# Two-layer transformer trunk: two attention kinds, gated convolution MLP, layer norm

A Trainium2 kernel in raw Bass, and a series of changes to it. Each change is traced through the code, then its result is given.

The sync engine streams weight chunks of two 128-row tiles by 512 columns into the four-slot ring `raw`. ACT writes each chunk's high part to `w_hi`, DVE writes the remainder to `w_lo`, and PE multiplies them into PSUM banks `2 * s` and `2 * s + 1`; `raw_in`, `high_ready`, `low_ready` and `chunks_used` order the ring. Token tiles are transposed by PE in `xt_turn` into banks 4 to 7 and evacuated by ACT and DVE into `xh` and `xl`. GpSimd builds the attention bias through DRAM, copies keys and values for each head group, and scales the residual `res`. Every order between engines is a hand-counted semaphore, and a loop's thresholds grow with its turn.

## The inputs

The reference program's inputs, by name, type and shape:

~~~text
x: float32 [1, 256, 2048]
a_w_qkv: float32 [1, 2048, 2560]
a_w_o: float32 [1, 2048, 2048]
a_sinks: float32 [1, 32]
rel_bias: float32 [32, 32]
b_w_qkvf: float32 [1, 2048, 6176]
b_f_bias: float32 [1, 32]
b_w_o: float32 [1, 2048, 2048]
ffn_w_up: float32 [2, 2048, 11264]
ffn_conv_w: float32 [2, 3, 11264]
ffn_conv_b: float32 [2, 11264]
ffn_w_down: float32 [2, 5632, 2048]
ln_g: float32 [2, 2, 2048]
ln_b: float32 [2, 2, 2048]
~~~

## The kernel

This version passes the check below. Parts that the changes do not touch are left out, as marked.

~~~python
import math
from contextlib import ExitStack
import concourse.bass as bass
from concourse import mybir
FP32 = mybir.dt.float32
F32R = mybir.dt.float32r
ALU = mybir.AluOpType
ACT = mybir.ActivationFunctionType
P = 128
D = 2048
SEQ = 256
MT = SEQ // P
DEPTH = 2
HD = 64
HEADS = D // HD
KV_HEADS = 4
BUCKETS = 32
MAX_DIST = 128
D_FF = 5632
COLS = 512
KT = D // P
FT = D_FF // P
HG = 8
GROUPS = HEADS // HG
UP_PAIRS = D_FF // COLS
OUT_GROUPS = D // COLS
RING = 4
AHEAD = 3
LOW_AHEAD = 2
ALPHA = (2 * DEPTH) ** 0.25
SCALE = HD ** -0.5
LN_EPS = 1e-5
GP_COLS = slice(3 * COLS, D)
MASKED = -3.0e38
SPAN = 3 * P
FIRST_STEP = 3
STEPS = HG + 3
KC = KT // 2
FC = FT // 2
CH_A_KV = 0
CH_A_Q = CH_A_KV + KC
CH_O = [CH_A_Q + GROUPS * KC]
CH_UP = [CH_O[0] + OUT_GROUPS * KC]
CH_DOWN = [CH_UP[0] + 2 * UP_PAIRS * KC]
CH_B = CH_DOWN[0] + OUT_GROUPS * FC
# ... lines 46 to 48 left out
CH_END = CH_DOWN[1] + OUT_GROUPS * FC
TURN_A_KV = 0
TURN_A_QT = 2
TURN_A_Q = 0
TURN_O = [(TURN_A_QT + GROUPS, TURN_A_Q + GROUPS)]
TURN_UP = [tuple(t + 2 for t in TURN_O[0])]
TURN_DOWN = [tuple(t + 2 * UP_PAIRS for t in TURN_UP[0])]
TURN_B = tuple(t + 2 for t in TURN_DOWN[0])
# ... lines 57 to 59 left out
TT_A = 0
TT_UP = [TT_A + 1 + GROUPS]
TT_B = TT_UP[0] + 2 * UP_PAIRS
TT_UP.append(TT_B + 2 * GROUPS)
LATE = KT - KT // GROUPS
OUT_DONE = 2 * KT - KT // GROUPS
WOVEN_OUT = [(i, k) for ks in (range(LATE), range(LATE, KT)) for i in range(2) for k in ks]
# ... lines 67 to 74 left out
    def link(self, ins):
        ins.then_inc(self.sem, 1)
        self.n += 1
        self.eng.wait_ge(self.sem, self.base + self.n)
    def enter(self, i, per):
        self.start, self.per = self.n + (self.base if isinstance(self.base, int) else 0), per
        self.base, self.n = i * per + self.start, 0
    def leave(self, turns):
        assert self.n == self.per, (self.n, self.per)
        self.base, self.n = self.start + turns * self.per, 0
def trunk(nc, x, a_w_qkv, a_w_o, a_sinks, rel_bias, b_w_qkvf, b_f_bias, b_w_o,
          ffn_w_up, ffn_conv_w, ffn_conv_b, ffn_w_down, ln_g, ln_b, out):
    ctx = ExitStack()
    with ctx:
        def sb(name, shape, dt=FP32, where=ctx):
            return where.enter_context(nc.sbuf_tensor(name, shape, dt))
        def sem(name):
            return ctx.enter_context(nc.semaphore(name))
# ... lines 93 to 146 left out
        ps = ctx.enter_context(nc.psum_tensor("ps", [P, 8, COLS], FP32))
        S_BANK, O_BANK, PT_BANK, X_BANK = 4, 6, 7, 4
        rel_dram = nc.dram_tensor("rel_by_distance", (HEADS, P, SPAN), FP32).ap()
        cum_dram = nc.dram_tensor("minus_cumulated_decay", (HEADS, SEQ), FP32).ap()
# ... lines 151 to 167 left out
        scores_used = sem("scores_used")
        probs_ready = sem("probs_ready")
        probsT_turned = sem("probsT_turned")
        probsT_ready = sem("probsT_ready")
        pv_done = sem("pv_done")
        o_ready = sem("o_ready")
        oT_turned = sem("oT_turned")
        oT_high = sem("oT_high")
        oT_low = sem("oT_low")
        rel_built = sem("rel_built")
        rel_out = sem("rel_out")
        bias_ready = sem("bias_ready")
        kv_ready = sem("kv_ready")
        conv_started = sem("conv_started")
        silu_done = sem("silu_done")
        prod_ready = sem("prod_ready")
        hid_high = sem("hid_high")
        hid_low = sem("hid_low")
        cw_ready = sem("cw_ready")
        var_ready = sem("var_ready")
# ... lines 188 to 206 left out
        out_done = sem("out_done")
        gp_in = sem("gp_in")
        dve_own = sem("dve_own")
        act_own = sem("act_own")
        gp_own = sem("gp_own")
        block = ctx.enter_context(nc.Block())
        def k_tiles(w):
            return w.rearrange("(k p) n -> p k n", p=P)
        def bank(s, m):
            return ps[:, 2 * s + m, :]
        @block.sync
        def _(sp):
            def load_input(i):
                sp.dma_start(res[:, :, i * COLS:(i + 1) * COLS],
                             x[0].rearrange("(m p) d -> p m d", p=P)[:, :, i * COLS:(i + 1) * COLS]).then_inc(res_in[i], 16)
            def repeat_bias(n):
                if n == 0:
                    sp.wait_ge(rel_built, 1)
                else:
                    sp.wait_ge(rel_out, 16 * n)
                heads = slice(n * HG, (n + 1) * HG)
                sp.dma_start(rel_dram[heads], reld[heads, :].unsqueeze(1).to_broadcast([HG, P, SPAN])).then_inc(rel_out, 16)
            def load_chunk(w, col, b4, loc, c):
                if not (isinstance(b4, int) and 4 * b4 + loc < RING):
                    sp.wait_ge(low_ready, b4 * 4 + (loc - RING + 1))
                sp.dma_start(raw[:, loc % RING], w[:, 2 * c:2 * c + 2, bass.ds(col, COLS)]).then_inc(raw_in[loc % RING], 16)
            def load_group(w, col, b4, loc0, chunks):
                for c in range(chunks):
                    load_chunk(w, col, b4, loc0 + c, c)
            wa = k_tiles(a_w_qkv[0])
            wb = k_tiles(b_w_qkvf[0])
            for c in range(KC):
                if c < 4:
                    load_input(c)
                load_chunk(wa, D, CH_A_KV // 4, c, c)
                if c == 3:
                    repeat_bias(0)
                if c == 7:
                    repeat_bias(1)
            for n in range(2):
                load_group(wa, n * COLS, n * (KC // 4) + CH_A_Q // 4, 0, KC)
                repeat_bias(n + 2)
            with sp.Fori(2, GROUPS) as n:
                load_group(wa, n * COLS, n * (KC // 4) + CH_A_Q // 4, 0, KC)
            for l in range(DEPTH):
                if l == 1:
                    with sp.Fori(0, GROUPS) as n:
                        for part in range(3):
                            load_group(wb, n * COLS + part * D, n * (3 * KC // 4) + CH_B // 4, part * KC, KC)
                wo = k_tiles((a_w_o if l == 0 else b_w_o)[0])
                for loc, (i, k) in enumerate(WOVEN_OUT[::2]):
                    load_chunk(wo, i * COLS, CH_O[l] // 4, loc, k // 2)
                for i in range(2, OUT_GROUPS):
                    load_group(wo, i * COLS, CH_O[l] // 4, i * KC, KC)
                wu = k_tiles(ffn_w_up[l])
                with sp.Fori(0, UP_PAIRS) as n:
                    for i in range(2):
                        load_group(wu, n * COLS + i * D_FF, n * (2 * KC // 4) + CH_UP[l] // 4, i * KC, KC)
# ... lines 265 to 269 left out
            for i in (0, 1, 3, 2):
                if i < 3:
                    sp.wait_ge(fin_ready, 2 * i + 2)
                else:
                    sp.wait_ge(fin_gp, 2)
                sp.dma_start(ov[:, :, i * COLS:(i + 1) * COLS], res[:, :, i * COLS:(i + 1) * COLS]).then_inc(out_done, 16)
            sp.wait_ge(out_done, 64)
        @block.gpsimd
        def _(gp):
            own = Links(gp, gp_own)
            own.link(gp.memset(ident[:, :], 0.0))
            gp.affine_select(out=ident[:, :], in_=ident[:, :], compare_op=ALU.not_equal, fill=1.0, base=0,
                             pattern=[[-1, P]], channel_multiplier=1).then_inc(ident_ready, 1)
            gp.dma_start(sinks[:, 0, :], a_sinks[0:1, :].to_broadcast([P, HEADS])).then_inc(gp_in, 16)
            gp.dma_start(relT[:, :], rel_bias.rearrange("b h -> h b"), allow_slow_non_contiguous=True).then_inc(gp_in, 16)
            own.link(gp.memset(reld[:, :], MASKED))
            gp.wait_ge(gp_in, 32)
            own.link(gp.tensor_scalar(sinks[:, 1, :], sinks[:, 0, :], -1.0, None, ALU.mult))
            for b in range(BUCKETS):
                ds_ = [d for d in range(P) if bucket(d) == b]
                lo, n = 2 * P - 1 - ds_[-1], len(ds_)
                last = gp.tensor_copy(reld[:, lo:lo + n], relT[:, b:b + 1].to_broadcast([HEADS, n]))
            own.link(last)
            gp.sem_inc(rel_built, 1)
            with gp.Fori(0, GROUPS) as n:
                own.enter(n, 0)
                gp.wait_ge(rel_out, n * 16 + 16)
                gp.wait_ge(scores_used, n * HG)
                off = n * (HG * P * SPAN)
                for lo, hi, at in ((P, SPAN, P - 1), (0, P, 2 * P - 1)):
                    gp.dma_start(bias[:, :, lo:hi], bass.AP(rel_dram.tensor, off + at, [[SPAN - 1, P], [P * SPAN, HG], [1, hi - lo]])).then_inc(gp_in, 16)
                gp.wait_ge(probs_ready, n * HG)
                gp.tensor_copy(sinkc[:, :, :], sinks[:, :, bass.ds(n * HG, HG)])
                gp.wait_ge(acc_free[0], 2 * (TURN_A_KV + 2))
                gp.wait_ge(scores_ready, n * HG)
                gp.tensor_copy(kT[:, 0:1, :], kTall[:, bass.ds(n, 1), :]).then_inc(kv_ready, 1)
                gp.wait_ge(pv_done, n * HG)
                gp.tensor_copy(vv[:, :, 0:HD], vall[:, :, bass.ds(n * HD, HD)]).then_inc(kv_ready, 1)
                gp.wait_ge(gp_in, n * 32 + 64)
                gp.wait_ge(kv_ready, n * 2 + 2)
                gp.sem_inc(bias_ready, 1)
                own.leave(GROUPS)
            gp_loads = 32 + 32 * GROUPS
            def scale_residual(l, s, count, loads):
                row_g, row_b = ln_g[l, s:s + 1, :], ln_b[l, s:s + 1, :]
                for i in range(4):
                    cols = slice(i * COLS, (i + 1) * COLS)
                    gp.dma_start(lnp[:, 0, :], row_g[:, cols].to_broadcast([P, COLS])).then_inc(gp_in, 16)
                    gp.dma_start(lnp[:, 1, :], row_b[:, cols].to_broadcast([P, COLS])).then_inc(gp_in, 16)
                    loads += 32
                    gp.wait_ge(gp_in, loads)
                    gp.wait_ge(xt_turned, KC * (count + 1) + 2 * (i + 1))
                    for m in range(MT):
                        last = gp.tensor_tensor(res[:, m, cols], res[:, m, cols], lnp[:, 0, :], ALU.mult)
                    own.link(last)
                    for m in range(MT):
                        last = gp.tensor_tensor(res[:, m, cols], res[:, m, cols], lnp[:, 1, :], ALU.add)
                    last.then_inc(res_ready, 1)
                    gp.wait_ge(res_ready, 4 * count + i + 1)
                return loads
# ... lines 330 to 336 left out
            conv_weights(0)
            gp.wait_ge(chunks_used, CH_B)
            gp.dma_start(wf[:, :, :], k_tiles(b_w_qkvf[0])[:, :, 3 * D:3 * D + HEADS]).then_inc(wf_in, 16)
            gp.dma_start(fbc[:, :], b_f_bias.rearrange("a h -> h a"), allow_slow_non_contiguous=True).then_inc(wf_in, 16)
            gp_loads = scale_residual(0, 1, 1, gp_loads)
            gp.wait_ge(cum_ready, 1)
            gp.dma_start(cum_dram, fs[8][:, :]).then_inc(gp_in, 16)
            gp_loads += 16
            gp.wait_ge(gp_in, gp_loads)
            gp.wait_ge(cumq_ready, 1)
            with gp.Fori(0, GROUPS) as n:
                own.enter(n, 2)
                gp.wait_ge(scores_used, n * HG + GROUPS * HG)
                off = n * (HG * SEQ)
                gp.dma_start(bias[:, :, P:SPAN], bass.AP(cum_dram.tensor, off, [[0, P], [SEQ, HG], [1, 2 * P]])).then_inc(gp_in, 16)
                gp.dma_start(bias[:, :, 0:P], bass.AP(cum_dram.tensor, off, [[0, P], [SEQ, HG], [1, P]])).then_inc(gp_in, 16)
                gp.wait_ge(gp_in, n * 32 + (gp_loads + 32))
                def add_query(a, m):
                    return gp.tensor_tensor(bias[:, :, a:a + P], bias[:, :, a:a + P],
# ... lines 356 to 367 left out
            conv_weights(1)
            gp.wait_ge(chunks_used, CH_DOWN[1])
            for i, src in enumerate((ln_g, ln_b)):
                gp.dma_start(lnfull[:, i, :], src[1, 1:2, :].to_broadcast([P, D])).then_inc(full_in, 16)
            gp.wait_ge(full_in, 32)
            for m in range(MT):
# ... lines 374 to 377 left out
        def _(act):
            def split(b4, loc):
                if isinstance(b4, int) and 4 * b4 + loc >= CH_END:
                    return
                act.wait_ge(raw_in[loc % RING], b4 * 16 + 16 * (loc // RING + 1))
                if not (isinstance(b4, int) and 4 * b4 + loc < RING):
                    act.wait_ge(chunks_used, b4 * 4 + (loc - RING + 1))
                act.activation(w_hi[:, loc % RING], raw[:, loc % RING], ACT.Copy).then_inc(high_ready, 1)
            def slots(b4, loc0, nk=KT):
                for k in range(nk):
                    if k == nk - 2:
                        split(b4, loc0 + k // 2 + AHEAD)
                    yield k
                    if k % 2 == 0 and k != nk - 2:
                        split(b4, loc0 + k // 2 + AHEAD)
            def split_run(b4, loc0, count):
                while loc0 % 4 and count:
                    split(b4, loc0)
                    loc0, count = loc0 + 1, count - 1
                if count >= 8:
                    with act.Fori(0, count // 4) as i:
                        for c in range(4):
                            split(i + (b4 + loc0 // 4), c)
                    loc0, count = loc0 + count // 4 * 4, count % 4
                for c in range(count):
                    split(b4, loc0 + c)
            def xt_evacuate(xi, l, s, g):
                if xi == 0:
                    act.wait_ge(xt_turned, g + 1)
                    src = ps[:, X_BANK + g % 4, :].rearrange("p (a t) -> p a t", a=2)
                else:
                    act.wait_ge(xt_full, KC * (xi - 1) + g + 1)
                    src = cg[:, 2 * (g % 2):2 * (g % 2) + 2, :]
                act.activation(xh[:, 2 * g:2 * g + 2, :], src, ACT.Copy).then_inc(xt_high, 1)
            def tok_copy(s, used, batch, scale=1.0):
                act.wait_ge(tok_turned, batch)
                act.wait_ge(chunks_used, used)
                act.activation(tok[:, 0, :], bank(s, 0), ACT.Copy, scale=scale).then_inc(acc_free[s], 1)
            def turned_copy(dst, s, batch):
# ... lines 417 to 458 left out
            def mixer_a():
                own_b4 = CH_A_KV // 4
                for k in slots(own_b4, 0):
                    if k % 2 == 0 and k // 2 + 2 < KC:
                        xt_evacuate(0, 0, 0, k // 2 + 2)
                for k in slots(CH_A_Q // 4, 0):
                    if k == 0:
                        act.wait_ge(chunks_used, CH_A_Q)
                        act.wait_ge(par_turned, 3)
                        act.activation(vall[:, 0, :], bank(0, 0)[:, KV_HEADS * HD:], ACT.Copy)
                        both = tok[:, 0, :].rearrange("p (h c d) -> p h c d", c=2, d=HD)
                        for c in range(2):
                            last = act.activation(both[:, :, c, :], bank(0, 0)[:, 0:KV_HEADS * HD].rearrange("p (h d) -> p h d", d=HD), ACT.Copy)
                        last.then_inc(acc_free[0], 1)
                    if k == 2:
                        turned_copy(kTall, 0, TT_A)
                def turn(n, b4, nk=KT):
                    tok_copy(1, n * KC + CH_A_Q, n + TT_A, SCALE)
                    for k in slots(b4, 0, nk):
                        if k == 2:
                            turned_copy(qT, 0, n + TT_A)
                        attention_slot(k, (n - 1) * HG, (n - 1) * 2, (n - 1) * 4, True)
                with act.Fori(0, GROUPS - 1) as i:
                    turn(i + 1, i * (KC // 4) + (CH_A_Q + KC) // 4)
                turn(GROUPS, CH_O[0] // 4, 2 * KT)
            def mixer_b():
                def turn(n, b4, first=False, nk=KT):
                    if not first:
                        act.wait_ge(pv_done, n * HG + (GROUPS - 1) * HG)
                        act.wait_ge(chunks_used, n * (3 * KC) + CH_B)
                        act.activation(vv[:, 0, :], bank(0, 0), ACT.Copy).then_inc(acc_free[0], 1)
                    for k in slots(b4, 0, nk):
# ... lines 491 to 526 left out
            def up_copy(l, n):
                tok_copy(1, n * (2 * KC) + (CH_UP[l] + 2 * KC), n * 2 + (TT_UP[l] + 1))
            def up_finish(k, l, n):
                if k in (3, 5):
                    conv(cu, 1, l, n, k - 3, hid_low, n + l * UP_PAIRS)
                if k == 11:
                    act.wait_ge(prod_ready, n + (l * UP_PAIRS + 1))
                    act.activation(hid_h[:, bass.ds(n * 4, 4), :], cu[:, :, :], ACT.Copy).then_inc(hid_high, 1)
            def mlp(l):
                def turn(n, b4, first=False):
                    if not first:
                        up_copy(l, n - 1)
                    for k in slots(b4, 0):
                        if first:
                            if k % 2 == 0 and k // 2 + 2 < KC:
                                xt_evacuate(1 + 2 * l, l, 0, k // 2 + 2)
                        else:
                            up_finish(k, l, n - 1)
                    tok_copy(0, n * (2 * KC) + (CH_UP[l] + KC), n * 2 + TT_UP[l])
                    for k in slots(b4, KC):
                        if k in (3, 5):
                            conv(cg, 0, l, n, k - 3, prod_ready, n + l * UP_PAIRS)
                        if k == 9:
                            act.wait_ge(acc_free[0], n * 4 + 2 * (TURN_UP[l][0] + 2))
                            act.activation(cg[:, :, :], cg[:, :, :], ACT.Silu).then_inc(silu_done, 1)
# ... lines 552 to 588 left out
        def _(dve):
            own = Links(dve, dve_own)
            def split(b4, loc):
                if isinstance(b4, int) and 4 * b4 + loc >= CH_END:
                    return
                dve.wait_ge(high_ready, b4 * 4 + (loc + 1))
                if not (isinstance(b4, int) and 4 * b4 + loc < RING):
                    dve.wait_ge(chunks_used, b4 * 4 + (loc - RING + 1))
                s = loc % RING
                dve.tensor_tensor(w_lo[:, s], raw[:, s], w_hi[:, s].bitcast(FP32), ALU.subtract).then_inc(low_ready, 1)
            def slots(b4, loc0, nk=KT):
                for k in range(nk):
                    if k == nk - 2:
                        split(b4, loc0 + k // 2 + LOW_AHEAD)
                    yield k
                    if k % 2 == 0 and k != nk - 2:
                        split(b4, loc0 + k // 2 + LOW_AHEAD)
            def split_run(b4, loc0, count):
                while loc0 % 4 and count:
                    split(b4, loc0)
                    loc0, count = loc0 + 1, count - 1
                if count >= 8:
                    with dve.Fori(0, count // 4) as i:
                        for c in range(4):
                            split(i + (b4 + loc0 // 4), c)
                    loc0, count = loc0 + count // 4 * 4, count % 4
                for c in range(count):
                    split(b4, loc0 + c)
            def xt_evacuate(xi, l, s, g):
                if xi == 0:
                    src = ps[:, X_BANK + g % 4, :].rearrange("p (a t) -> p a t", a=2)
                else:
                    src = cg[:, 2 * (g % 2):2 * (g % 2) + 2, :]
                high = xh[:, 2 * g:2 * g + 2, :].bitcast(FP32)
                dve.wait_ge(xt_high, KC * xi + g + 1)
                dve.tensor_tensor(xl[:, 2 * g:2 * g + 2, :], src, high, ALU.subtract).then_inc(xt_low, 1)
# ... lines 625 to 640 left out
            def tok_copy(s, used, batch, scale=None):
                dve.wait_ge(tok_turned, batch)
                dve.wait_ge(chunks_used, used)
                if scale is None:
                    dve.tensor_copy(tok[:, 1, :], bank(s, 1)).then_inc(acc_free[s], 1)
# ... lines 646 to 650 left out
            def attend(s, hc, group, sink):
# ... lines 652 to 666 left out
                if 0 <= j < HG:
                    dve.wait_ge(probsT_turned, hc + (j + 1))
                    if j >= 2:
                        dve.wait_ge(pv_done, hc + (j - 1))
                    dve.tensor_copy(probT[:, j % 2, :], ps[:, PT_BANK, 0:SPAN]).then_inc(probsT_ready, 1)
            def out_norm(q, hc, quads, sink):
                dve.wait_ge(probs_ready, hc + 4 * (q + 1))
# ... lines 674 to 680 left out
                dve.tensor_tensor(onorm[:, :, :].rearrange("p m (j d) -> p (m j) d", d=HD),
                                  ps[:, O_BANK, :].rearrange("p (g d) -> p g d", d=HD),
                                  rden[:, q, :].unsqueeze(2).to_broadcast([P, MT * 4, HD]), ALU.mult).then_inc(o_ready, 1)
            def out_low(q, quads, kt):
                dve.wait_ge(oT_high, quads + (q + 1))
# ... lines 686 to 699 left out
            def residual(s, turn, used, n, pieces):
                dve.wait_ge(chunks_used, used)
                if pieces:
                    dve.wait_ge(res_ready, pieces)
                cols = bass.ds(n * COLS, COLS)
                for m in range(MT):
                    dve.scalar_tensor_tensor(res[:, m, cols], res[:, m, cols], ALPHA, bank(s, m), ALU.mult, ALU.add)\
                       .then_inc(acc_free[s], 1)
                dve.wait_ge(acc_free[s], 2 * (turn + 1))
                for m in range(MT):
                    last = dve.bn_stats(stats[:, m, bass.ds(n, 1), :].rearrange("p a b -> p (a b)"), res[:, m, cols])
                return last
# ... lines 712 to 752 left out
            def mixer_a():
                for k in slots(CH_A_KV // 4, 0):
                    if k % 2 == 0 and k // 2 + 2 < KC:
                        xt_evacuate(0, 0, 0, k // 2 + 2)
                    if k == 7:
                        dve.wait_ge(par_turned, 1)
                        dve.tensor_copy(lncol[:, :, :, :, :].rearrange("p a l s k -> p (a l s k)"), ps[:, 2, 0:P]).then_inc(par_ready, 1)
                        for l in range(DEPTH):
                            dve.wait_ge(par_turned, l + 2)
                            dve.tensor_copy(convcol[:, l].rearrange("p w t -> p (w t)"), ps[:, 2 + (1 + l) % 2, 0:8 * FT]).then_inc(par_ready, 2)
                for k in slots(CH_A_Q // 4, 0):
                    if k == 0:
                        dve.wait_ge(chunks_used, CH_A_Q)
                        dve.wait_ge(par_turned, 3)
                        dve.tensor_copy(vall[:, 1, :], bank(0, 1)[:, KV_HEADS * HD:])
                        both = tok[:, 1, :].rearrange("p (h c d) -> p h c d", c=2, d=HD)
                        for c in range(2):
                            last = dve.tensor_copy(both[:, :, c, :], bank(0, 1)[:, 0:KV_HEADS * HD].rearrange("p (h d) -> p h d", d=HD))
                        last.then_inc(acc_free[0], 1)
                    if k == 2:
                        turned_copy(kTall, 0, TT_A)
                def turn(n, b4, nk=KT):
                    tok_copy(1, n * KC + CH_A_Q, n + TT_A, SCALE)
                    for k in slots(b4, 0, nk):
                        if k == 2:
                            turned_copy(qT, 0, n + TT_A)
                        attention_slot(k, (n - 1) * HG, (n - 1) * 2, (n - 1) * 4, n - 1, True)
                        if k == OUT_DONE:
                            out_residual(0, 0)
                with dve.Fori(0, GROUPS - 1) as i:
                    own.enter(i, 4)
                    turn(i + 1, i * (KC // 4) + (CH_A_Q + KC) // 4)
                    own.leave(GROUPS - 1)
                turn(GROUPS, CH_O[0] // 4, 2 * KT)
            def decay(k):
# ... lines 788 to 810 left out
                if k == 13:
                    dve.wait_ge(cum_turned, 1)
                    dve.tensor_copy(cumq[:, :, :], ps[:, 7, 0:MT * HEADS].rearrange("p (m h) -> p m h", m=MT)).then_inc(cumq_ready, 1)
            def mixer_b():
                def turn(n, b4, first=False, nk=KT):
                    if not first:
                        dve.wait_ge(pv_done, n * HG + (GROUPS - 1) * HG)
                        dve.wait_ge(chunks_used, n * (3 * KC) + CH_B)
                        dve.tensor_copy(vv[:, 1, :], bank(0, 1)).then_inc(acc_free[0], 1)
                    for k in slots(b4, 0, nk):
                        if first:
                            xt_next(2, 0, 1, k)
                            if k == 13:
                                dve.wait_ge(wf_high, 1)
                                dve.tensor_tensor(wf_lo[:, :, :], wf[:, :, :], wf_hi[:, :, :].bitcast(FP32), ALU.subtract).then_inc(wf_low, 1)
                            continue
                        attention_slot(k, (n + (GROUPS - 1)) * HG, (n + (GROUPS - 1)) * 2, (n - 1) * 4, n + (GROUPS - 1), False)
                        if k == OUT_DONE:
                            out_residual(1, 0)
                    if nk > KT:
                        return
                    tok_copy(0, n * (3 * KC) + (CH_B + KC), n * 2 + TT_B, SCALE)
                    for k in slots(b4, KC):
                        if k == 2:
                            turned_copy(qT, 0, n * 2 + TT_B)
                        if first:
                            decay(k)
                    tok_copy(1, n * (3 * KC) + (CH_B + 2 * KC), n * 2 + (TT_B + 1))
                    for k in slots(b4, 2 * KC):
                        if k == 2:
                            turned_copy(kT, 1, n * 2 + (TT_B + 1))
# ... lines 842 to 859 left out
            def up_copy(l, n):
                tok_copy(1, n * (2 * KC) + (CH_UP[l] + 2 * KC), n * 2 + (TT_UP[l] + 1))
# ... lines 862 to 872 left out
            def mlp(l):
                def turn(n, b4, first=False):
                    if not first:
                        up_copy(l, n - 1)
                    for k in slots(b4, 0):
                        if first:
                            xt_next(1 + 2 * l, l, 0, k)
                        else:
                            up_finish(k, l, n - 1)
                    tok_copy(0, n * (2 * KC) + (CH_UP[l] + KC), n * 2 + TT_UP[l])
                    for k in slots(b4, KC):
                        if k in (5, 7):
                            conv(cg, 0, l, n, k - 5)
                turn(0, CH_UP[l] // 4, first=True)
                with dve.Fori(0, UP_PAIRS - 1) as i:
                    own.enter(i, 4)
                    turn(i + 1, i * (2 * KC // 4) + (CH_UP[l] + 2 * KC) // 4)
                    own.leave(UP_PAIRS - 1)
                b4, (t0, t1) = CH_DOWN[l] // 4, TURN_DOWN[l]
                pieces = 4 if l == 0 else 12
                up_copy(l, UP_PAIRS - 1)
                for k in slots(b4, 0, KT):
                    up_finish(k, l, UP_PAIRS - 1)
                split_run(b4, KC + LOW_AHEAD, FC - KC)
                for n in range(1, OUT_GROUPS):
                    residual((n - 1) % 2, (t0, t1)[(n - 1) % 2] + (n - 1) // 2, CH_DOWN[l] + n * FC, n - 1, pieces)
                    split_run(b4, n * FC + LOW_AHEAD, FC - (LOW_AHEAD if l == DEPTH - 1 and n == OUT_GROUPS - 1 else 0))
                n = OUT_GROUPS
                return residual((n - 1) % 2, (t0, t1)[(n - 1) % 2] + (n - 1) // 2, CH_DOWN[l] + n * FC, n - 1, pieces)
            xt_evacuate(0, 0, 0, 0)
            split(0, 0)
            xt_evacuate(0, 0, 0, 1)
            for c in range(1, LOW_AHEAD):
                split(0, c)
            mixer_a()
            for l in range(DEPTH):
                if l == 1:
                    mixer_b()
                norm_and_first(1 + 2 * l, l, 0, out_projection(l))
                last = mlp(l)
                if l == 0:
                    norm_and_first(2, 0, 1, last)
            layer_norm(4, last)
            dve.wait_ge(full_in, 32)
            for i in range(3):
                cols = slice(i * COLS, (i + 1) * COLS)
                for m in range(MT):
                    last = dve.scalar_tensor_tensor(res[:, m, cols], res[:, m, cols], mv[:, m, 0:1], lnfull[:, 0, cols],
# ... lines 921 to 926 left out
        def _(pe):
            def product(s, k, nk, lh, ll, slot):
                for m in range(MT):
                    rows = slice(m * P, (m + 1) * P)
# ... lines 931 to 934 left out
                return last
            def group(s, turn, b4, loc0, lh=xh, ll=xl, nk=KT, before=None):
                pe.wait_ge(acc_free[s], 2 * turn)
                for k in range(nk):
                    loc = loc0 + k // 2
                    if k % 2 == 0:
                        if before:
                            before(k // 2)
                        pe.wait_ge(low_ready, b4 * 4 + (loc + 1))
                    last = product(s, k, nk, lh, ll, loc % RING)
                    if k % 2 == 1:
                        last.then_inc(chunks_used, 1)
                    yield k
            def xt_turn(xi, g):
                if xi == 0:
                    pe.wait_ge(res_in[g // 2], 16)
                else:
                    pe.wait_ge(z0_ready, KC * (xi - 1) + g + 1)
                    pe.wait_ge(z1_ready, KC * (xi - 1) + g + 1)
                for a in range(2):
                    k = 2 * g + a
                    for m in range(MT):
                        last = pe.transpose(ps[:, X_BANK + g % 4, a * SEQ + m * P:a * SEQ + (m + 1) * P],
                                            res[:, m, k * P:(k + 1) * P], ident[:, :])
                last.then_inc(xt_turned, 1)
            def x_ready(xi):
                def before(c):
                    if c == 0:
                        xt_turn(xi, 0)
                        xt_turn(xi, 1)
                    pe.wait_ge(xt_low, KC * xi + c + 1)
                return before
            def x_next(xi, k):
                if k == 0:
                    xt_turn(xi, 2)
                if k % 2 == 0 and k // 2 + 3 < KC:
                    xt_turn(xi, k // 2 + 3)
            def turn_tok(s, turn, source_free, source_turns, n_tiles=4):
                pe.wait_ge(acc_free[source_free], source_turns)
                pe.wait_ge(acc_free[s], 2 * turn)
                for j in range(4):
                    for m in range(MT):
                        last = pe.transpose(ps[:, 2 * s + j // 2, (j % 2) * SEQ + m * P:(j % 2) * SEQ + (m + 1) * P],
                                            tok[:, m, j * P:(j + 1) * P], ident[:, :])
                last.then_inc(tok_turned, 1)
            def attend(s, hc, quads, shared, first_waits, value_waits):
                if s < HG:
# ... lines 982 to 990 left out
                    pe.matmul(o[:, 0:P], qT[rows, s // 2, 0:P], kT[rows, kt, 0:P], start=True, stop=True)
                    pe.matmul(o[:, P:SPAN], qT[rows, s // 2, P:SEQ], kT[rows, kt, :], start=True, stop=True).then_inc(scores_ready, 1)
                j = s - 2
                if 0 <= j < HG:
# ... lines 995 to 1001 left out
                if 0 <= j < HG:
# ... lines 1003 to 1011 left out
                    pe.matmul(o[1], pt[:, P:2 * P], vv[:, 0, cols], start=True, stop=False)
                    pe.matmul(o[1], pt[:, 2 * P:SPAN], vv[:, 1, cols], start=False, stop=True).then_inc(pv_done, 1)
            def turn_out(q, quads):
                pe.wait_ge(o_ready, quads + (q + 1))
# ... lines 1016 to 1028 left out
            def out_pair(l):
                for slot, (i, k) in enumerate(WOVEN_OUT):
# ... lines 1031 to 1033 left out
                    if slot == 0:
                        pe.wait_ge(oT_low, 2 * GROUPS * l + 2 * (GROUPS - 1))
                    if i == 0 and k in (LATE, LATE + 2):
                        pe.wait_ge(oT_low, 2 * GROUPS * l + 2 * (GROUPS - 1) + (k - LATE) // 2 + 1)
                    if slot % 2 == 0:
                        pe.wait_ge(low_ready, CH_O[l] + slot // 2 + 1)
                    last = product(s, k, KT, oh, ol, (slot // 2) % RING)
                    if slot % 2 == 1:
                        last.then_inc(chunks_used, 1)
                    yield slot
            def mixer_a():
                for k in group(0, TURN_A_KV, CH_A_KV // 4, 0, before=x_ready(0)):
                    x_next(0, k)
                    if k == 7:
                        pe.wait_ge(par_in, 96)
                        rows = tok[:, :, :].rearrange("p m (a b) -> p (m a) b", b=P)
                        pe.transpose(ps[:, 2, 0:P], cu[:, 0, 0:P], ident[:, :]).then_inc(par_turned, 1)
                        for l in range(DEPTH):
                            if l == 1:
                                pe.wait_ge(par_ready, 1)
                            for w in range(4):
                                last = pe.transpose(ps[:, 2 + (1 + l) % 2, w * 2 * FT:(w + 1) * 2 * FT],
                                                    rows[0:2 * FT, 4 * l + w, :], ident[0:2 * FT, 0:2 * FT])
                            last.then_inc(par_turned, 1)
                pe.wait_ge(par_ready, 5)
                for k in group(1, TURN_A_Q, CH_A_Q // 4, 0):
                    if k == 1:
                        turn_tok(0, TURN_A_KV + 1, 0, 2 * (TURN_A_KV + 1))
                def woven(k, n):
                    if k == 1:
                        turn_tok(0, n - 1 + TURN_A_QT, 1, 2 * (n + TURN_A_Q))
                    def first_waits():
                        pe.wait_ge(acc_free[0], 2 * (n + TURN_A_QT))
                        pe.wait_ge(kv_ready, 2 * n - 1)
                    attention_slot(k, (n - 1) * HG, (n - 1) * 2, True, first_waits, lambda: pe.wait_ge(kv_ready, 2 * n))
                with pe.Fori(0, GROUPS - 1) as i:
                    for k in group(1, i + (TURN_A_Q + 1), i * (KC // 4) + (CH_A_Q + KC) // 4, 0):
                        woven(k, i + 1)
                for k in out_pair(0):
                    woven(k, GROUPS)
            def mixer_b():
                t0, t1 = TURN_B
                def woven(k, n):
                    def first_waits():
                        pe.wait_ge(acc_free[1], 2 * (n * 2 + t1))
                        pe.wait_ge(acc_free[0], 2 * (n * 3 - 1 + t0))
                    attention_slot(k, (n + (GROUPS - 1)) * HG, (n + (GROUPS - 1)) * 2, False, first_waits,
                                   lambda: pe.wait_ge(acc_free[0], 2 * (n * 3 + t0)))
                def turn(n, b4, first=False):
                    for k in group(0, n * 3 + t0, b4, 0, before=x_ready(2) if first else None):
                        if first:
                            x_next(2, k)
                        else:
                            woven(k, n)
                    if first:
                        pe.wait_ge(wf_low, 1)
                        o = ps[0:HEADS, 6, 0:SEQ]
                        for k in range(KT):
                            pe.matmul(o, wf_lo[:, k, :], xh[:, k, :], start=(k == 0), stop=False)
                            pe.matmul(o, wf_hi[:, k, :], xl[:, k, :], start=False, stop=False)
                            last = pe.matmul(o, wf_hi[:, k, :], xh[:, k, :], start=False, stop=(k == KT - 1))
                        last.then_inc(fz_done, 1)
                    for k in group(1, n * 2 + t1, b4, KC):
                        if k == 1:
                            turn_tok(0, n * 3 + (t0 + 1), 0, 2 * (n * 3 + (t0 + 1)))
                        if first and k == 12:
                            pe.wait_ge(cum_ready, 1)
                            for m in range(MT):
                                last = pe.transpose(ps[:, 7, m * HEADS:(m + 1) * HEADS], fs[7][:, m * P:(m + 1) * P],
                                                    ident[0:HEADS, 0:HEADS])
                            last.then_inc(cum_turned, 1)
                    for k in group(0, n * 3 + (t0 + 2), b4, 2 * KC):
                        if k == 1:
                            turn_tok(1, n * 2 + (t1 + 1), 1, 2 * (n * 2 + (t1 + 1)))
                turn(0, CH_B // 4, first=True)
                with pe.Fori(0, GROUPS - 1) as i:
                    turn(i + 1, i * (3 * KC // 4) + (CH_B + 3 * KC) // 4)
                for k in out_pair(1):
                    woven(k, GROUPS)
            def out_projection(l):
                for i in range(2, OUT_GROUPS):
                    for k in group((i + 1) % 2, TURN_O[l][(i + 1) % 2] + 1, CH_O[l] // 4, i * KC, oh, ol):
                        pass
            def mlp(l):
                t0, t1 = TURN_UP[l]
                def turn(n, b4, first=False):
                    for k in group(0, n * 2 + t0, b4, 0, before=x_ready(1 + 2 * l) if first else None):
                        if first:
                            x_next(1 + 2 * l, k)
                        elif k == 2:
                            turn_tok(1, n * 2 + (t1 - 1), 1, 2 * (n * 2 + (t1 - 1)))
                    for k in group(1, n * 2 + t1, b4, KC):
                        if k == 2:
                            turn_tok(0, n * 2 + (t0 + 1), 0, 2 * (n * 2 + (t0 + 1)))
                turn(0, CH_UP[l] // 4, first=True)
                with pe.Fori(0, UP_PAIRS - 1) as i:
                    turn(i + 1, i * (2 * KC // 4) + (CH_UP[l] + 2 * KC) // 4)
                last_turn = t1 + 2 * UP_PAIRS - 1
                turn_tok(1, last_turn, 1, 2 * last_turn)
                with pe.Fori(0, OUT_GROUPS // 2) as n:
                    for i in range(2):
                        for k in group(i, n + TURN_DOWN[l][i], n * (2 * FC // 4) + CH_DOWN[l] // 4, i * FC, hid_h, hid_l, FT,
                                       before=lambda c: pe.wait_ge(hid_low, UP_PAIRS * (l + 1) - (1 if c < FC - 2 else 0))
                                       if c in (0, FC - 2) else None):
                            pass
            pe.wait_ge(ident_ready, 1)
# ... lines 1140 to 1145 left out
_INS = ['x', 'a_w_qkv', 'a_w_o', 'a_sinks', 'rel_bias', 'b_w_qkvf', 'b_f_bias', 'b_w_o',
        'ffn_w_up', 'ffn_conv_w', 'ffn_conv_b', 'ffn_w_down', 'ln_g', 'ln_b']
_OUTS = [((1, 256, 2048), 'float32')]
def kernel(**inputs):
# ... lines 1150 to 1155 left out
    for name in _INS:
        a = _np.ascontiguousarray(inputs[name])
        arrays[f"in_{name}_dram"] = a
        args.append(nc.dram_tensor(f"in_{name}_dram", a.shape, _mybir.dt.from_np(a.dtype), kind="ExternalInput").ap())
    for i, (shape, dtype) in enumerate(_OUTS):
        dt = _mybir.dt.from_np(_np.dtype(dtype))
        args.append(nc.dram_tensor(f"out_{i}_dram", shape, dt, kind="ExternalOutput").ap())
# ... lines 1163 to 1167 left out
~~~

## The check

Each version is built for the chip and then run in the instruction-level simulator with its race detector on. The run must end, and the outputs must be finite and agree with the reference within bounds. A version can fail by a data race (a PSUM bank conflict among them), a semaphore race, a deadlock, NaN or inf, wrong values, a read of memory that it has not written, or a refusal by the build. The simulator fills memory that was never written with NaN and refuses most reads of bytes that still belong to an earlier tile.

## Change 1, to the kernel above

~~~diff
--- before.py
+++ after.py
@@ -309,7 +309,7 @@
                 gp.wait_ge(kv_ready, n * 2 + 2)
                 gp.sem_inc(bias_ready, 1)
                 own.leave(GROUPS)
-            gp_loads = 32 + 32 * GROUPS
+            gp_loads = 48 + 32 * GROUPS
             def scale_residual(l, s, count, loads):
                 row_g, row_b = ln_g[l, s:s + 1, :], ln_b[l, s:s + 1, :]
                 for i in range(4):
@@ -385,10 +385,8 @@
                 act.activation(w_hi[:, loc % RING], raw[:, loc % RING], ACT.Copy).then_inc(high_ready, 1)
             def slots(b4, loc0, nk=KT):
                 for k in range(nk):
-                    if k == nk - 2:
-                        split(b4, loc0 + k // 2 + AHEAD)
                     yield k
-                    if k % 2 == 0 and k != nk - 2:
+                    if k % 2 == 0:
                         split(b4, loc0 + k // 2 + AHEAD)
             def split_run(b4, loc0, count):
                 while loc0 % 4 and count:
~~~

The change raises the starting count `gp_loads` from `32 + 32 * GROUPS` to `48 + 32 * GROUPS`, and makes the ACT `slots` issue its `split` after the yield at `k == nk - 2` too. Two things are to be checked: whether the DMAs issued bring `gp_in` to every threshold computed from `gp_loads`, and whether no wait in a slot body at `k == nk - 2` depends on the later `split`.

Before the attention loop gpsimd issues two DMAs on `gp_in`, for `sinks` and `relT`, which give 32. Each of the `GROUPS` = 4 turns issues two more into `bias`, 128 in all, so `gp_in` reaches 160 while `gp_loads` now starts at 176. The diff adds no DMA. The first call of `scale_residual` issues two DMAs into `lnp`, raises `loads` to 208 and executes `gp.wait_ge(gp_in, loads)`. The count stops at 160 + 32 = 192. Every later DMA on `gp_in` stands behind this wait on the same queue, so gpsimd waits for itself.

At slot 14 of 16 the moved `split` prepares chunk `loc0 + 10`. PE's slot 14 multiplies chunk `loc0 + 7`, and DVE's split there takes `loc0 + 9`, whose `w_hi` ACT wrote after slot 12. The move closes no circle.

`last.then_inc(res_ready, 1)` lies behind the stuck wait. DVE's `dve.wait_ge(res_ready, pieces)` in `residual`, which `mlp(0)` calls with `pieces` = 4, can never be met, and the kernel deadlocks.

Verdict: it deadlocks.

Result: the version deadlocked.

~~~text
DeadlockException: Deadlock detected!
simulate(): machine quiescent with 44 timeline(s) still parked — deadlock:
  core 0 I-10940: parked on SemWait { wait: SyncWait { sync_type: semaphore, id: 110, ant_name: Some("low_ready"), wait_mode: sem_ge_reg, wait_value: None, wait_reg: Some("SP_tmp_266") }, receive_overhead_ns: 0 }
  core 0 I-1643: parked on SemWait { wait: SyncWait { sync_type: semaphore, id: 164, ant_name: Some("gp_in"), wait_mode: sem_ge_imm, wait_value: Some(208), wait_reg: None }, receive_overhead_ns: 8 }
  core 0 I-2311: parked on SemWait { wait: SyncWait { sync_type: semaphore, id: 142, ant_name: Some("cw_ready"), wait_mode: sem_ge_imm, wait_value: Some(1), wait_reg: None }, receive_overhead_ns: 4 }
[cut]
~~~

## Change 2, to the kernel above

~~~diff
--- before.py
+++ after.py
@@ -965,10 +965,8 @@
                     pe.wait_ge(xt_low, KC * xi + c + 1)
                 return before
             def x_next(xi, k):
-                if k == 0:
-                    xt_turn(xi, 2)
-                if k % 2 == 0 and k // 2 + 3 < KC:
-                    xt_turn(xi, k // 2 + 3)
+                if k % 2 == 0 and k // 2 + 2 < KC:
+                    xt_turn(xi, k // 2 + 2)
             def turn_tok(s, turn, source_free, source_turns, n_tiles=4):
                 pe.wait_ge(acc_free[source_free], source_turns)
                 pe.wait_ge(acc_free[s], 2 * turn)
~~~

The change makes `x_next` issue one `xt_turn` per even slot, two groups ahead, in place of an extra one at slot 0 and then three ahead. Two things are to be checked: whether each group's `xt_turn` is issued before any PE wait that depends on its evacuation, and whether each bank at `X_BANK + g % 4` is evacuated before `xt_turn` writes it again.

`before(0)` turns groups 0 and 1; slot 2c then turns group c + 2, so groups 2 to 7 go out at slots 0 to 10. PE waits for group g's `xt_low` in `before(g)`, at slot 2g, which for groups 2 to 7 is four slots after turning it. With `xi` 0, DVE evacuates group c + 2 and splits chunk c + 2 in its slot 2c, while PE's slot 2c needs from DVE only group c and chunk c. At slot 7 PE waits on `par_ready`; DVE's `k == 7` copy follows its evacuation of group 5, which PE turned at slot 6. No PE wait stands ahead of a turn it needs.

`xt_turn(xi, g)` overwrites the bank of group g - 4. It follows `before(g - 2)`, which waited for `xt_low` of groups through g - 2. DVE adds to `xt_low` only after waiting on ACT's `xt_high`, so both have read the bank; for later `xi`, ACT first waits on `xt_full`, when the group already stands in `cg`. No group is turned earlier than in the kernel above, so each bank is free.

Verdict: it passes the check.

Result: the version passed the check.

## Change 3, on top of change 2

~~~diff
--- before.py
+++ after.py
@@ -1042,7 +1042,7 @@
             def mixer_a():
                 for k in group(0, TURN_A_KV, CH_A_KV // 4, 0, before=x_ready(0)):
                     x_next(0, k)
-                    if k == 7:
+                    if k == 5:
                         pe.wait_ge(par_in, 96)
                         rows = tok[:, :, :].rearrange("p m (a b) -> p (m a) b", b=P)
                         pe.transpose(ps[:, 2, 0:P], cu[:, 0, 0:P], ident[:, :]).then_inc(par_turned, 1)
~~~

The change moves the PE block that transposes the parameters in `mixer_a` from slot 7 to slot 5. Two things are to be checked: whether banks 2 and 3 of `ps` are free for these transposes at slot 5, and whether every `xt_turn` that ACT and DVE need before DVE's `k == 7` copies is issued before the PE waits on `par_ready`.

In `mixer_a` the running `group(0, ...)` accumulates in banks 0 and 1, and `xt_turn` uses banks 4 to 7. Banks 2 and 3 belong to `group(1, TURN_A_Q, ...)`, which starts only after `pe.wait_ge(par_ready, 5)`. The second use of bank 2, for `l == 1`, waits for `par_ready` 1. Both banks are free at slot 5.

`before(0)` turns groups 0 and 1, and `x_next` turns groups 2, 3 and 4 at slots 0, 2 and 4. At slot 5 `xt_turned` therefore ends at 5. PE issues the first parameter transposes and then stops at `pe.wait_ge(par_ready, 1)`.

That increment is DVE's `k == 7` copy. DVE's slot 6 comes first: `xt_evacuate(0, 0, 0, 5)` waits for `xt_high` 6. ACT's slot 6 would supply it, but its `xt_evacuate` of group 5 waits for `xt_turned` 6. The sixth turn is `x_next(0, 6)`, behind PE's `par_ready` wait. PE waits for DVE, DVE for ACT and ACT for PE, so the kernel deadlocks.

Verdict: it deadlocks.

Result: the version deadlocked.

~~~text
DeadlockException: Deadlock detected!
simulate(): machine quiescent with 15 timeline(s) still parked — deadlock:
  Core 0: ACT waits for PE, PE waits for DVE, DVE waits for ACT.
  The program has branches, so an instruction said to be still to come may never run.
  Core 0: ACT is stuck at I-1918 (Activation, kernel.py:411): xt_turned (Sem118) is 5 and must be >= 6. PE I-5817 (Matmult, kernel.py:957) would add 1, but comes 14 instructions after I-5801, where PE is stuck; 26 more instructions would add to it.
  Core 0: PE is stuck at I-5801 (Matmult, kernel.py:1053): par_ready (Sem117) is 0 and must be >= 1. DVE I-3431 (TensorCopy, kernel.py:759) would add 1, but comes 3 instructions after I-3426, where DVE is stuck; 2 more instructions would add to it.
[cut]
~~~

## Change 4, on top of change 2

~~~diff
--- before.py
+++ after.py
@@ -26,7 +26,6 @@
 OUT_GROUPS = D // COLS
 RING = 4
 AHEAD = 3
-LOW_AHEAD = 2
 ALPHA = (2 * DEPTH) ** 0.25
 SCALE = HD ** -0.5
 LN_EPS = 1e-5
@@ -239,14 +238,7 @@
                 if c < 4:
                     load_input(c)
                 load_chunk(wa, D, CH_A_KV // 4, c, c)
-                if c == 3:
-                    repeat_bias(0)
-                if c == 7:
-                    repeat_bias(1)
-            for n in range(2):
-                load_group(wa, n * COLS, n * (KC // 4) + CH_A_Q // 4, 0, KC)
-                repeat_bias(n + 2)
-            with sp.Fori(2, GROUPS) as n:
+            with sp.Fori(0, GROUPS) as n:
                 load_group(wa, n * COLS, n * (KC // 4) + CH_A_Q // 4, 0, KC)
             for l in range(DEPTH):
                 if l == 1:
@@ -290,10 +282,11 @@
                 lo, n = 2 * P - 1 - ds_[-1], len(ds_)
                 last = gp.tensor_copy(reld[:, lo:lo + n], relT[:, b:b + 1].to_broadcast([HEADS, n]))
             own.link(last)
-            gp.sem_inc(rel_built, 1)
+            gp.wait_ge(chunks_used, 1)
+            gp.dma_start(rel_dram, reld[:, :].unsqueeze(1).to_broadcast([HEADS, P, SPAN])).then_inc(gp_in, 16)
+            gp.wait_ge(gp_in, 48)
             with gp.Fori(0, GROUPS) as n:
                 own.enter(n, 0)
-                gp.wait_ge(rel_out, n * 16 + 16)
                 gp.wait_ge(scores_used, n * HG)
                 off = n * (HG * P * SPAN)
                 for lo, hi, at in ((P, SPAN, P - 1), (0, P, 2 * P - 1)):
@@ -305,11 +298,11 @@
                 gp.tensor_copy(kT[:, 0:1, :], kTall[:, bass.ds(n, 1), :]).then_inc(kv_ready, 1)
                 gp.wait_ge(pv_done, n * HG)
                 gp.tensor_copy(vv[:, :, 0:HD], vall[:, :, bass.ds(n * HD, HD)]).then_inc(kv_ready, 1)
-                gp.wait_ge(gp_in, n * 32 + 64)
+                gp.wait_ge(gp_in, n * 32 + 80)
                 gp.wait_ge(kv_ready, n * 2 + 2)
                 gp.sem_inc(bias_ready, 1)
                 own.leave(GROUPS)
-            gp_loads = 32 + 32 * GROUPS
+            gp_loads = 48 + 32 * GROUPS
             def scale_residual(l, s, count, loads):
                 row_g, row_b = ln_g[l, s:s + 1, :], ln_b[l, s:s + 1, :]
                 for i in range(4):
@@ -385,10 +378,8 @@
                 act.activation(w_hi[:, loc % RING], raw[:, loc % RING], ACT.Copy).then_inc(high_ready, 1)
             def slots(b4, loc0, nk=KT):
                 for k in range(nk):
-                    if k == nk - 2:
-                        split(b4, loc0 + k // 2 + AHEAD)
                     yield k
-                    if k % 2 == 0 and k != nk - 2:
+                    if k % 2 == 0:
                         split(b4, loc0 + k // 2 + AHEAD)
             def split_run(b4, loc0, count):
                 while loc0 % 4 and count:
@@ -598,11 +589,9 @@
                 dve.tensor_tensor(w_lo[:, s], raw[:, s], w_hi[:, s].bitcast(FP32), ALU.subtract).then_inc(low_ready, 1)
             def slots(b4, loc0, nk=KT):
                 for k in range(nk):
-                    if k == nk - 2:
-                        split(b4, loc0 + k // 2 + LOW_AHEAD)
                     yield k
-                    if k % 2 == 0 and k != nk - 2:
-                        split(b4, loc0 + k // 2 + LOW_AHEAD)
+                    if k % 2 == 0:
+                        split(b4, loc0 + k // 2 + AHEAD)
             def split_run(b4, loc0, count):
                 while loc0 % 4 and count:
                     split(b4, loc0)
@@ -893,16 +882,16 @@
                 up_copy(l, UP_PAIRS - 1)
                 for k in slots(b4, 0, KT):
                     up_finish(k, l, UP_PAIRS - 1)
-                split_run(b4, KC + LOW_AHEAD, FC - KC)
+                split_run(b4, KC + AHEAD, FC - KC)
                 for n in range(1, OUT_GROUPS):
                     residual((n - 1) % 2, (t0, t1)[(n - 1) % 2] + (n - 1) // 2, CH_DOWN[l] + n * FC, n - 1, pieces)
-                    split_run(b4, n * FC + LOW_AHEAD, FC - (LOW_AHEAD if l == DEPTH - 1 and n == OUT_GROUPS - 1 else 0))
+                    split_run(b4, n * FC + AHEAD, FC - (AHEAD if l == DEPTH - 1 and n == OUT_GROUPS - 1 else 0))
                 n = OUT_GROUPS
                 return residual((n - 1) % 2, (t0, t1)[(n - 1) % 2] + (n - 1) // 2, CH_DOWN[l] + n * FC, n - 1, pieces)
             xt_evacuate(0, 0, 0, 0)
             split(0, 0)
             xt_evacuate(0, 0, 0, 1)
-            for c in range(1, LOW_AHEAD):
+            for c in range(1, AHEAD):
                 split(0, c)
             mixer_a()
             for l in range(DEPTH):
@@ -960,13 +949,12 @@
             def x_ready(xi):
                 def before(c):
                     if c == 0:
-                        xt_turn(xi, 0)
-                        xt_turn(xi, 1)
+                        for g in range(4):
+                            xt_turn(xi, g)
+                    elif c + 3 < KC:
+                        xt_turn(xi, c + 3)
                     pe.wait_ge(xt_low, KC * xi + c + 1)
                 return before
-            def x_next(xi, k):
-                if k % 2 == 0 and k // 2 + 2 < KC:
-                    xt_turn(xi, k // 2 + 2)
             def turn_tok(s, turn, source_free, source_turns, n_tiles=4):
                 pe.wait_ge(acc_free[source_free], source_turns)
                 pe.wait_ge(acc_free[s], 2 * turn)
@@ -1041,8 +1029,7 @@
                     yield slot
             def mixer_a():
                 for k in group(0, TURN_A_KV, CH_A_KV // 4, 0, before=x_ready(0)):
-                    x_next(0, k)
-                    if k == 7:
+                    if k == 5:
                         pe.wait_ge(par_in, 96)
                         rows = tok[:, :, :].rearrange("p m (a b) -> p (m a) b", b=P)
                         pe.transpose(ps[:, 2, 0:P], cu[:, 0, 0:P], ident[:, :]).then_inc(par_turned, 1)
@@ -1079,9 +1066,7 @@
                                    lambda: pe.wait_ge(acc_free[0], 2 * (n * 3 + t0)))
                 def turn(n, b4, first=False):
                     for k in group(0, n * 3 + t0, b4, 0, before=x_ready(2) if first else None):
-                        if first:
-                            x_next(2, k)
-                        else:
+                        if not first:
                             woven(k, n)
                     if first:
                         pe.wait_ge(wf_low, 1)
@@ -1116,9 +1101,7 @@
                 t0, t1 = TURN_UP[l]
                 def turn(n, b4, first=False):
                     for k in group(0, n * 2 + t0, b4, 0, before=x_ready(1 + 2 * l) if first else None):
-                        if first:
-                            x_next(1 + 2 * l, k)
-                        elif k == 2:
+                        if k == 2 and not first:
                             turn_tok(1, n * 2 + (t1 - 1), 1, 2 * (n * 2 + (t1 - 1)))
                     for k in group(1, n * 2 + t1, b4, KC):
                         if k == 2:
~~~

The change writes `rel_dram` with one gpsimd DMA, splits low parts `AHEAD` chunks ahead, moves the `xt_turn` calls into `before`, and transposes parameters at slot 5. Two things are to be checked: whether every `xt_turn` needed before DVE's `k == 7` copies precedes the PE's `par_ready` wait, and whether the `gp_in` thresholds match the DMAs issued and order the `rel_dram` write before its reads.

`before(0)` turns groups 0 to 3, `before(1)` group 4 and `before(2)` group 5, so six groups are turned before PE's slot 5. DVE's slot 6 evacuates group 5 and then splits chunk 6, and ACT splits that chunk after its own slot 6. Both splits wait for `chunks_used` 3, which the product at `k` = 5 supplies before its `yield`. All that DVE needs ahead of its `k == 7` copies thus precedes PE's `par_ready` wait. Group c + 3 takes the bank of group c - 1, released by the `xt_low` wait in `before(c - 1)`.

`sinks` and `relT` bring `gp_in` to 32. `own.link(last)` waits for the fill of `reld`, and `chunks_used` 1 needs from gpsimd only `ident`, built earlier. The `rel_dram` DMA brings 48, and `gp.wait_ge(gp_in, 48)` precedes the loop; the Trainium skill's page "DMA: Bandwidth & Descriptors" says the full 16 means all data landed. Turn n reaches 48 + 32(n + 1) = `n * 32 + 80`, and four turns reach 176 = `48 + 32 * GROUPS`. Both places hold.

Verdict: it passes the check.

Result: the version passed the check.

## Change 5, on top of change 2

~~~diff
--- before.py
+++ after.py
@@ -305,7 +305,7 @@
                 gp.tensor_copy(kT[:, 0:1, :], kTall[:, bass.ds(n, 1), :]).then_inc(kv_ready, 1)
                 gp.wait_ge(pv_done, n * HG)
                 gp.tensor_copy(vv[:, :, 0:HD], vall[:, :, bass.ds(n * HD, HD)]).then_inc(kv_ready, 1)
-                gp.wait_ge(gp_in, n * 32 + 64)
+                gp.wait_ge(gp_in, n * 32 + 80)
                 gp.wait_ge(kv_ready, n * 2 + 2)
                 gp.sem_inc(bias_ready, 1)
                 own.leave(GROUPS)
~~~

The change raises the `gp_in` threshold that gpsimd waits for before incrementing `bias_ready` in the first attention loop from `n * 32 + 64` to `n * 32 + 80`. Two things are to be checked: whether `bias_ready` is incremented only after both `bias` DMAs of that turn have landed, and whether the DMAs issued before the wait bring `gp_in` to `n * 32 + 80` in every turn.

`gp.sem_inc(bias_ready, 1)` stands behind the `gp_in` wait on the gpsimd queue. The DMAs for `sinks` and `relT` add 32, and each turn's pair into `bias` adds 32, so through turn n the sum is 32 + 32(n + 1) = `n * 32 + 64`. The new threshold lies above that sum, so it cannot be passed before both DMAs of the turn have added their full counts. `bias_ready` is never raised early.

In turn 0 the DMAs issued before the wait give 16 + 16 + 16 + 16 = 64, and the wait asks for 80. The copies into `rel_dram` are issued by the sync engine and count on `rel_out`, so they add nothing to `gp_in`.

The next DMA on `gp_in` is the first `bias` load of turn 1, behind the wait in the same loop on the same queue. The wait needs 16 more, those need turn 1, and turn 1 needs the wait to pass. Gpsimd waits for itself in turn 0, `bias_ready` stays at 0, `scale_residual` is never reached, and the kernel deadlocks.

Verdict: it deadlocks.

Result: the version deadlocked.

~~~text
DeadlockException: Deadlock detected!
simulate(): machine quiescent with 24 timeline(s) still parked — deadlock:
  Core 0: PL waits for an instruction of its own.
  The program has branches, so an instruction said to be still to come may never run.
  Core 0: PL is stuck at I-11094 (FusedRegOps, just after kernel.py:307): gp_in (Sem164) is 64 and must be >= 80. PL I-1598 (DMACopy, kernel.py:300) adds 16 on each pass of its loop, and PL is stuck in that loop at I-11094; 28 more instructio
~~~
